# A change to a kernel

A Trainium2 kernel in raw Bass. Each change is traced through the code before it is run; then its result is given, and at the end why.

## The inputs

From the reference program:

~~~python
D_MODEL = 2048
BATCH = 1
SEQ = 256
DEPTH = 1
GRID_W = 64
CTX_LEN = 256
GLA_HEADS = 8
GLA_DK = 64
GLA_DV = 128
GLA_RANK = 16
GLA_TAU = 16.0
GLA_CHUNK = 64
DIFF_HEADS = 8
DIFF_DQK = 64
DIFF_DV = 128
D_FF = 5632
CONV_W = 3
Q_BLOCK = 128
ROPE_THETA = 10000.0
EPS = 1e-6
GLA_QK = GLA_HEADS * GLA_DK
GLA_V = GLA_HEADS * GLA_DV
DIFF_QK = DIFF_HEADS * 2 * DIFF_DQK
DIFF_V = DIFF_HEADS * DIFF_DV
IN_SIZES = [GLA_QK, GLA_QK, GLA_V, GLA_V, GLA_RANK, GLA_RANK, DIFF_QK, DIFF_QK, DIFF_V]
D_IN = sum(IN_SIZES)
IN_OFFSETS = [int(v) for v in np.cumsum(IN_SIZES)[:-1]]
MEM_LEN = 256
NEG_BIG = 1e9
MLA_HEADS = 8
MLA_NOPE = 128
MLA_ROPE = 64
MLA_V = 128
MLA_Q_RANK = 512
MLA_KV_RANK = 512
NSA_HEADS = 4
NSA_DK = 192
NSA_DV = 128
CMP_LEN = 32
CMP_STRIDE = 16
SLC_LEN = 64
SLC_TOPN = 16
WIN = 512
MEM_HEADS = 4
MEM_DH = 128
MLA_WIDTH = MLA_HEADS * MLA_V
NSA_WIDTH = NSA_HEADS * NSA_DV
MEM_WIDTH = MEM_HEADS * MEM_DH
MIX_WIDTH = MLA_WIDTH + NSA_WIDTH + MEM_WIDTH
def setup_inputs(seed=0):
    out = dict(first_inputs(seed))
    for name, value in second_inputs(seed + 1).items():
        if name != "x":
            out[name + "_2"] = value
    return out
def setup_inputs(seed=0):
    import zlib
    import numpy as np
    out = dict(_drawn_inputs(seed))
    spreads = {}
    factors = {'b_ada': 3.055,
     'norm1_w': 4.773,
     'b_a_f': 3.277,
     'b_a_b': 3.605,
     'gla_onorm_w': 8.0,
     'diff_qnorm_w': 8.0,
     'diff_knorm_w': 8.0,
     'lambda_q1': 6.512,
     'lambda_k1': 8.0,
     'lambda_q2': 6.924,
     'lambda_k2': 8.0,
     'diff_onorm_w': 8.0,
     'b_gate': 8.0,
     'norm2_w': 3.852,
     'conv_b': 8.0,
     'norm_g_2': 8.0,
     'q_norm_g_2': 8.0,
     'kv_norm_g_2': 8.0,
     'cmp_pe_k_2': 22.737,
     'cmp_pe_v_2': 64.0,
     'cmp_w1k_2': 5.479,
     'cmp_w2k_2': 5.324,
     'mem_norm_g_2': 8.0,
     'final_norm_g_2': 31.215}
    for name, (base, spread) in spreads.items():
        noise = np.random.default_rng([zlib.crc32(name.encode()), seed]).standard_normal(out[name].shape)
        drawn = base * np.exp(spread * noise) if base else spread * noise
        out[name] = __import__('jax').numpy.asarray(drawn.astype(out[name].dtype))
    for name, factor in factors.items():
        out[name] = (out[name] * factor).astype(out[name].dtype)
    return out
~~~

## The kernel

This version passes the check below. Parts that the changes do not touch are left out, as marked.

~~~python
import math
from contextlib import ExitStack
import numpy as np
import concourse.bass as bass
from concourse import mybir
F32 = mybir.dt.float32
F32R = mybir.dt.float32r
I32 = mybir.dt.int32
ACT = mybir.ActivationFunctionType
ALU = mybir.AluOpType
AXX = mybir.AxisListType.X
P = 128
T = 256
D = 2048
KD = D // P
EPS = 1e-6
DFF = 5632
KF = DFF // P
# ... lines 19 to 23 left out
NCMP = T // 16 - 1
# ... lines 25 to 50 left out
def shape_constants():
# ... lines 52 to 84 left out
    end = n * 16 + 31
# ... lines 86 to 94 left out
SLOT_WORDS = 1024
HALVES = 3
KFA = 24
EXTRA = [("ada0", "gk", [5120 + SLOT_WORDS * n for n in range(6)], None),
# ... lines 99 to 104 stand in the diff
ADA_COLS = [2048 * part + 512 * q for q in range(4) for part in (0, 1)]
ADA_COLS += [2048 * part + 512 * q for part in (3, 4, 2, 5) for q in range(4)]
KEYS_IN = {(3, 1): 0, (3, 5): 1, (5, 1): 2, (5, 5): 3, (7, 1): 4, (7, 4): 5}
KEYS_AFTER = {(3, 4): 0, (3, 7): 1, (5, 3): 2, (5, 6): 3, (7, 3): 4}
ROWS_BANK = [4, 0, 4, 6, 4, 6, 4, 6]
BANKS = {"ga": (0,)}
# ... lines 111 to 117 stand in the diff
               [f"o2{n}" for n in range(4)]):
# ... lines 119 to 124 stand in the diff
    n = rows // kp
    return [(w, row + r * kp, min(kt, n - r), kp, col, width) for r in range(0, n, kt)]
GLA_OUT, DIFF, MIX_STEPS = 30, 48, 96
class Stream:
    def __init__(self):
        self.chunks, self.job, self.kind, self.nth = [], {}, [], []
        self.counts = [0, 0, 0]
        self.sums_at, self.fold_at, self.keep_at = {}, {}, {}
        ada = {a: panel("w_ada", c, 512) for a, c in enumerate(ADA_COLS)}
# ... lines 134 to 141 left out
        self.beside([("gv0", panel("w_in", 1024, 512)), ("gv1", panel("w_in", 1536, 512)),
                     ("dk0", panel("w_in", 4128, 512)), ("dk1", panel("w_in", 4640, 512)),
                     ("dv0", panel("w_in", 5152, 512)), ("dv1", panel("w_in", 5664, 512))], ada, range(8, 16), 2, 3)
# ... lines 145 to 147 left out
            self.add(f"gate{n}", panel("w_gate", 512 * n, 512))
        self.beside([(f"pg{n}", panel("w_proj_gla", 512 * n, 512, rows=1024)) for n in range(4)]
# ... lines 150 to 156 stand in the diff
        for name, chunks in ups[KFA // 2:]:
            self.add(name, chunks)
# ... lines 159 to 162 left out
        jobs = [(name, panel("w_in_2", col, width, kt=min(8, SLOT_WORDS // width))) for name, col, width in IN2]
# ... lines 164 to 166 left out
        for n, (name, c) in enumerate((name, c) for name, chunks in jobs for c in chunks):
            self.add(name, [c])
            step = n - 2
# ... lines 170 to 185 left out
        for first, final, offsets, free in EXTRA:
# ... lines 187 to 190 left out
        for g in range(len(self.chunks)):
            s = min((n for n, (a, b, _, _) in enumerate(self.places) if a <= g < b),
                    key=lambda n: users[n][-1] if users[n] else -1)
# ... lines 194 to 198 left out
    def add(self, name, chunks, kind=0):
        for c in chunks:
            self.job.setdefault(name, []).append(len(self.chunks))
            self.chunks.append(c)
# ... lines 203 to 211 stand in the diff
            self.add(name, [c])
            s = self.counts[0] - 3
            for a, i in at.pop(n - 2, ()):
# ... lines 215 to 224 stand in the diff
            for b in BANKS[job]:
                turns[b] += 1
# ... lines 227 to 232 stand in the diff
        return ("weights_split", "plain_multiplied", "modulation_summed")[self.kind[g]], self.nth[g] + 1
    def done(self, name):
        g = self.job[name][-1]
        return ("split_multiplied", "plain_multiplied", "modulation_summed")[self.kind[g]], self.nth[g] + 1
M_CST = 0
M_VEC = M_CST + NCONST1
M_ADA = M_VEC + NVEC
M_CSIL = M_ADA + 192
# ... lines 241 to 246 left out
M_HL = M_RAW + SLOTS * SLOT_WORDS
M_X = M_HL + HALVES * 2 * SLOT_WORDS
M_Y = M_X + 4 * KD * T
M_END = M_Y + 22176 + 512
def build(nc, dram, out_dram, x_spill):
    st = Stream()
    ctx = ExitStack()
    with ctx:
        sems = {}
        def S(name):
            if name not in sems:
                sems[name] = ctx.enter_context(nc.semaphore(name))
            return sems[name]
# ... lines 260 to 270 left out
        def cut(flat, *shape):
            if len(shape) == 2:
                return flat.rearrange("p (a b) -> p a b", a=shape[0])
            if len(shape) == 3:
                return flat.rearrange("p (a b c) -> p a b c", a=shape[0], b=shape[1])
            if len(shape) == 4:
                return flat.rearrange("p (a b c d) -> p a b c d", a=shape[0], b=shape[1], c=shape[2])
            return flat
# ... lines 279 to 284 left out
        def bank(b, a=0, n=512):
            return psum[:, b * 512 + a:b * 512 + a + n]
        def banks(b, n=2):
            return psum[:, b * 512:(b + n) * 512]
        def C(name, parts=P):
# ... lines 290 to 293 left out
        def V(name, k=0, n=1):
            return vec[:, VROW[name] + k:VROW[name] + k + n]
        cst = area(M_CST, NCONST1)
        vec = area(M_VEC, NVEC)
        ada = area(M_ADA, 96, 2)
# ... lines 299 to 307 left out
        def half(g, part):
            w, row, kt, kp, col, width = st.chunks[g]
            at = M_HL + (st.nth[g] % HALVES) * 2 * SLOT_WORDS + part * SLOT_WORDS
            n = 2 if (w, col) == ("w_in_2", 1024) else 1
            return areaR(at, SLOT_WORDS)[0:kp, 0:kt * width * n].rearrange("p (k n) -> p k n", k=kt)
        def four_ranks(g):
            at = M_HL + (st.nth[g] % HALVES) * 2 * SLOT_WORDS
# ... lines 315 to 332 left out
        X, XR = area(M_X, 2, 2, KD, T), areaR(M_X, 2, 2, KD, T)
# ... lines 334 to 337 left out
        gv = Y(3072, 4, 1024)
# ... lines 339 to 376 left out
        ftap = [Y(11280 + 1024 * b, 4, T) for b in range(2)]
# ... lines 378 to 386 left out
        hidk, hidv = area(M_ADA, 2, 16), area(M_ADA + 32, 16)
        hexp, hsel = area(M_ADA + 48, 48), area(M_ADA + 96, NCMP)
        hrow = area(M_X + 6656, 320)
# ... lines 390 to 393 left out
        vcmp = area(M_CSIL + 48, P)
# ... lines 395 to 432 left out
        def _(pool):
            nvec = 0
            def rows_in(row, n, view):
                nonlocal nvec
                done = 0
# ... lines 438 to 465 left out
            for lv in range(9):
                buf = KQ[lv % 2][:, 1, :, :]
                if lv == 0:
                    for b in BANKS["gq"]:
                        pool.wait_ge(S(f"bank_emptied{b}"), st.before("gq")[1][b])
# ... lines 471 to 478 left out
            pool.wait_ge(S("split_multiplied"), st.done("pg3")[1])
# ... lines 480 to 482 left out
            pool.wait_ge(S("split_multiplied"), st.done("pd3")[1])
# ... lines 484 to 489 left out
            pool.wait_ge(S("g2_kept"), 4)
# ... lines 491 to 509 left out
        def keys_seen(kind, qt):
            return NCMP if kind == "cmp" else T if kind == "mem" else P * (qt + 1)
# ... lines 512 to 518 stand in the diff
                return nc.tensor.transpose(out, in_, C("ident", n)[:, 0:n])
            def gemm_chunk(job, q, products):
                g = st.job[job][q]
                first, final = q == 0, q == len(st.job[job]) - 1
                pe.wait_ge(S("weights_split"), st.nth[g] + 1)
                w, row, kt, kp, col, width = st.chunks[g]
                k0 = sum(st.chunks[x][2] for x in st.job[job][:q])
                hi, lo = half(g, 0), half(g, 1)
                todo = [products(k0 + k, hi[:, k, :], lo[:, k, :]) for k in range(kt)]
                tiles = len(todo[0])
                opened = set()
                for m in range(tiles):
# ... lines 531 to 542 stand in the diff
                        last.then_inc(S("tiles_done"), 1)
                last.then_inc(S("split_multiplied"), 1)
                if final:
                    for b in BANKS[job]:
                        turns[b] += 1
            def gemm(job, products, ready=None):
                for q in range(len(st.job[job])):
                    if ready:
                        ready(q)
                    gemm_chunk(job, q, products)
                    modulation(st.nth[st.job[job][q]])
                    next(side, None)
# ... lines 555 to 560 left out
            def both_rows(k, hi, lo):
                out = []
                for t in range(4):
                    a = [XR[:, t // 2, part, k, (t % 2) * P:(t % 2 + 1) * P] for part in range(2)]
                    out.append((2 * t, bank(t), [(a[0], hi), (a[1], hi), (a[0], lo)]))
                return out
            def features(s, act, width=512, m=P):
                def products(k, hi, lo):
                    a = [act[0][:, k, :], act[1][:, k, :]]
# ... lines 570 to 575 stand in the diff
                    out = []
                    for t in range(2):
                        a = [act[part][:, k, t * P:(t + 1) * P] for part in range(2)]
                        out.append((4 * s + 2 * t, bank(2 * s + t, 0, width), [(a[0], hi), (a[1], hi), (a[0], lo)]))
                    return out
# ... lines 581 to 598 left out
            def ada_fold(a):
                if a < 8:
                    pe.wait_ge(S("ada_rows_copied"), a + 1)
                else:
                    pe.wait_ge(S("modulation_summed"), st.done(f"ada{a}")[1])
# ... lines 604 to 614 left out
                else:
                    if a == 16:
                        pe.wait_ge(S("ada_kept"), 16)
# ... lines 618 to 623 stand in the diff
                if s in st.fold_at:
                    ada_fold(st.fold_at[s])
# ... lines 626 to 710 left out
            def key_norms():
                for g in range(4):
# ... lines 713 to 716 left out
                    for b in range(2):
                        end = mm(bank(6 + b), C("blk64"), qtmp[:, b * 512:b * 512 + 512], start=True, stop=True)
# ... lines 719 to 722 left out
                    for b in range(2):
                        end = mm(bank(6, b * T, T), C("rot16"), dk[:, 2 * g + b, 0, :], start=True, stop=True)
# ... lines 725 to 864 left out
            hL = parts_of(0)
# ... lines 866 to 886 left out
            def turn_unit(name, src, u, before):
                pe.wait_ge(S(f"{name}_scales_ready"), 1)
                if before + u >= 4:
                    pe.wait_ge(S("units_read"), before + u - 3)
# ... lines 891 to 900 left out
            def norm2_chunk(q):
                pe.wait_ge(S("norm2_ready"), q + 1)
                if q >= 1 and q + 3 < 8:
# ... lines 904 to 910 stand in the diff
            def hidden(first):
                def ready(q):
                    pe.wait_ge(S("ffn_hidden"), first + (2 * q + 1) // 4 + 1)
# ... lines 914 to 918 left out
            def mem_units():
                for _ in range(14):
                    yield
                pe.wait_ge(S("g2_kept"), 4)
# ... lines 923 to 962 left out
            def rotation(n):
                name = f"uq{n}" if n < 4 else "krope"
                b = BANKS[name][-1]
                pe.wait_ge(S(f"bank_emptied{b}"), st.before(name)[1][b])
# ... lines 967 to 1016 left out
            def turn_gates():
                for b in BANKS["kvw"]:
                    pe.wait_ge(S(f"bank_emptied{b}"), st.before("kvw")[1][b])
# ... lines 1020 to 1023 left out
            def second_block():
                for step in range(ATT + 60):
                    if step == 6:
                        pe.wait_ge(S("cmp_loaded"), 64)
                        for h in range(2):
# ... lines 1029 to 1035 stand in the diff
                        for v in range(2):
                            pe.wait_ge(S("low_squared"), v + 1)
                            for k in range(4):
                                last = mm(bank(4 + v, 0, T), C("ones"), lowsq[:, v, k, :], start=k == 0, stop=k == 3)
                            last.then_inc(S("low_summed"), 1)
                    if step == 43:
                        pe.wait_ge(S("cmp_rows_copied"), 2)
# ... lines 1043 to 1060 stand in the diff
                    if a == 11:
                        pe.wait_ge(S("nsa_gates_ready"), 1)
                    if 2 <= a < UNITS:
# ... lines 1064 to 1075 left out
            def window_pair(s):
                def products(k, hi, lo):
                    a = [hC[0][:, k, :], hC[1][:, k, :]]
                    out = [(4 * s, bank(2 * s, 0, T), three(a, hi[:, 256:384], lo[:, 256:384])),
                           (4 * s, bank(2 * s, T, T)[0:76, :], three(a, hi[:, 384:460], lo[:, 384:460]))]
                    for t in range(2):
                        x = [v[:, t * P:(t + 1) * P] for v in a]
                        out.append((4 * s + 2, bank(2 * s + 1, t * T, T),
                                    [(x[0], hi[:, 0:T]), (x[1], hi[:, 0:T]), (x[0], lo[:, 0:T])]))
                    return out
# ... lines 1086 to 1127 left out
        def _(act):
            A = nc.scalar.activation
            roots = 0
            side = iter(())
            def copy(out, in_, scale=1.0):
                return A(out, in_, ACT.Copy, scale=scale)
# ... lines 1134 to 1147 left out
            def filled(name, i):
                if i < len(BANKS[name]) - 1:
                    act.wait_ge(S("tiles_done"), st.before(name)[0] + i + 1)
                else:
                    act.wait_ge(S("split_multiplied"), st.done(name)[1])
                return bank(BANKS[name][i]), S(f"bank_emptied{BANKS[name][i]}")
# ... lines 1154 to 1308 left out
            def mixers():
# ... lines 1310 to 1321 left out
                for t in range(27, MIX_STEPS):
# ... lines 1323 to 1372 left out
                    if n in (36, 39):
                        b = n // 39
                        act.wait_ge(S("od_summed"), b + 1)
                        logs(tmp[:, 1024 * b:1024 * b + 1024], banks(4 + 2 * b), P).then_inc(S("od_logs"), 1)
# ... lines 1377 to 1380 left out
                    if n in (42, 43):
                        b = n - 42
                        act.wait_ge(S("heads_scaled"), b + 3)
                        copy(odR[0][:, 4 * b:4 * b + 4, :], dq[:, 4 * b:4 * b + 4, :]).then_inc(S("heads_rounded"), 1)
                    yield
            def columns_out(name):
                dst = gq if name == "gq" else (dq if name[1] == "q" else gr)[:, 4 * int(name[2]):4 * int(name[2]) + 4, :]
                for b in range(2):
                    src, emptied = filled(name, b)
                    copy(dst[:, 2 * b:2 * b + 2, :], cut(src, 2, T), 0.125 if name == "gq" else 1.0).then_inc(emptied, 1)
                act.drain()
            def gates_out(n):
# ... lines 1393 to 1396 left out
                for b in range(2):
                    src, emptied = filled(f"gate{n}", b)
                    for m in range(2):
                        f = 4 * n + 2 * b + m
                        last = A(X[:, 1, f // 16, f % 16, :], src[:, m * T:(m + 1) * T], ACT.Tanh, scale=0.5,
                                 bias=nbgate[:, f:f + 1])
# ... lines 1403 to 1436 left out
            def unit(name, u, dst, gain, bias=None):
                act.wait_ge(S(f"{name}_turned"), u + 1)
                for j in range(2):
# ... lines 1440 to 1443 left out
                    else:
                        last = A(dst[:, k, :], src, ACT.Identity, scale=gain(k), bias=bias(k))
                last.then_inc(S("units_read"), 1)
            def norm2_unit(u):
                unit("norm2", u, X[:, 0, 1, :, :], lambda k: amod[:, 2, k:k + 1], lambda k: ada[:, 48 + k, 0:1])
            rsqrt(small[:, 58:60])
# ... lines 1450 to 1474 stand in the diff
                    round_chunk(st.nth[g] + 2)
                    if i == 0 and q + 3 < 8:
                        norm2_unit(q + 3)
                    next(side, None)
                steps(f"uv{i}")
# ... lines 1480 to 1485 left out
            def mem_units():
                act.wait_ge(S("ffn_hidden"), KF // 4)
# ... lines 1488 to 1524 left out
            for b in range(2):
                src, emptied = filled("km", b)
                copy(km[:, 2 * b:2 * b + 2, :], cut(src, 2, T)).then_inc(emptied, 1)
            steps("vm")
            for t in range(2):
                src, emptied = filled("vm", t)
                copy(vm[:, t, :], src).then_inc(emptied, 1)
# ... lines 1532 to 1550 left out
            def second_block():
                for step in range(ATT + 60):
                    if step in (26, 30):
                        rsqrt(lowrs[:, step // 4 - 6, :])
                    if step == 42:
                        act.wait_ge(S("plain_multiplied"), st.done("cmpv")[1])
# ... lines 1557 to 1563 stand in the diff
                        exp2(a - 2)
                    if 0 <= a - 4 < UNITS:
                        copy2(a - 4)
                    if a >= 7 and a % 2 and a // 2 - 3 < len(OUTS):
                        p = a // 2 - 3
                        if OUT_LAST[p]:
                            act.wait_ge(S("out2_ready"), p + 1)
                            copy(out_tile(OUTS[p][1]), bank(7, OUT_SLOT[p] % 2 * T, T)).then_inc(S("out2_copied"), 1)
# ... lines 1572 to 1578 left out
            for name, _, width in IN2:
                steps(name)
                if name in ("cq", "ckv"):
                    v = int(name == "ckv")
                    for b in range(2):
# ... lines 1584 to 1587 left out
                        copy(low[:, v, 1, 2 * b:2 * b + 2, :], cut(src, 2, T)).then_inc(emptied, 1)
# ... lines 1589 to 1598 left out
                elif name == "kc":
                    src, emptied = filled(name, 0)
                    copy(kcT[0:96, :, :], cut(src[0:96, :], 2, T)).then_inc(emptied, 1)
                elif name in ("qn0", "qn1"):
                    n = int(name[2])
                    src, emptied = filled(name, 0)
                    copy(qn[:, 2 * n:2 * n + 2, :], cut(src, 2, T), NSA_SCALE).then_inc(emptied, 1)
                    src, emptied = filled(name, 1)
                    copy(qn[:, 4 + n, :], src[:, 0:T], NSA_SCALE).then_inc(emptied, 1)
                elif name in ("krope", "vc"):
                    src, emptied = filled(name, 0)
                    copy(kpe if name == "krope" else vcT, src[:, 0:T]).then_inc(emptied, 1)
                else:
                    for b in range(2):
                        src, emptied = filled(name, b)
                        copy(qm[:, 2 * b:2 * b + 2, :], cut(src, 2, T), MEM_SCALE).then_inc(emptied, 1)
            for n in range(4):
                steps(f"uq{n}")
                src, emptied = filled(f"uq{n}", 0)
                copy(mqn[:, 2 * n:2 * n + 2, :], cut(src, 2, T), MLA_SCALE).then_inc(emptied, 1)
                src, emptied = filled(f"uq{n}", 1)
                copy(mqr[:, n, :], src[:, 0:T], MLA_SCALE).then_inc(emptied, 1)
            for n in range(4):
                steps(f"ukv{n}")
                src, emptied = filled(f"ukv{n}", 0)
                copy(mkn[:, 2 * n:2 * n + 2, :], cut(src, 2, T)).then_inc(emptied, 1)
                src, emptied = filled(f"ukv{n}", 1)
                copy(mv[:, :, 256 * n:256 * n + 256], cut(src, 2, T)).then_inc(emptied, 1)
            for name, _, _ in ZJOBS:
                steps(name)
                for b in range(2):
                    src, emptied = filled(name, b)
                    m = 4 * int(name[1]) + 2 * b
                    A(z[:, m:m + 2, :], cut(src, 2, T), ACT.Tanh, scale=0.5).then_inc(S("z_tanh"), 1)
            for _ in side:
                pass
            for n in range(4):
# ... lines 1636 to 1639 left out
                for t in range(2):
                    b = BANKS[f"o2{n}"][t]
                    act.wait_ge(S(f"bank_emptied{b}"), st.before(f"o2{n}")[1][b])
# ... lines 1643 to 1651 left out
        def _(dve):
            v = nc.vector
            tt, ts, stt = v.tensor_tensor, v.tensor_scalar, v.scalar_tensor_tensor
# ... lines 1655 to 1675 left out
            def filled(name, i):
                if i < len(BANKS[name]) - 1:
                    dve.wait_ge(S("tiles_done"), st.before(name)[0] + i + 1)
                else:
                    dve.wait_ge(S("split_multiplied"), st.done(name)[1])
                return bank(BANKS[name][i]), S(f"bank_emptied{BANKS[name][i]}")
# ... lines 1682 to 1759 left out
            def split_tokens(q, r):
# ... lines 1761 to 1765 left out
                hi, lo = (XR[:, :, part, k:k + 2, :] for part in range(2))
# ... lines 1767 to 1849 left out
            def level_gaps(lv):
# ... lines 1851 to 1861 left out
                def halves(x):
                    x = x.rearrange("p a (n b) -> p a n b", b=2 * s)
                    return x[:, :, :, 0:s], x[:, :, :, s:2 * s]
# ... lines 1865 to 1991 left out
            for n in range(4):
                steps(f"pd{n}")
                for b in range(2):
                    f = 4 * n + 2 * b
                    src, emptied = filled(f"pd{n}", b)
                    stt(ptmp[b], X[:, 1, 1, f:f + 2, :], 1.0, cut(src, 2, T), ALU.add, ALU.mult).then_inc(emptied, 1)
# ... lines 1998 to 2000 left out
                    split_values(XR[:, 0, 0, f:f + 2, :], XR[:, 0, 1, f:f + 2, :], ptmp[b]).then_inc(S("merged"), 1)
            def add_rows(name, n, gain, kept):
                c = slice(512 * n, 512 * n + 512)
                for t in range(2):
# ... lines 2005 to 2007 left out
                    stt(otmp[:, 2 * (n % 2) + t, :], src, 0.5, gain[:, c], ALU.mult, ALU.mult).then_inc(emptied, 1)
# ... lines 2009 to 2027 left out
            def unit(name, u, before, lc):
                dve.wait_ge(S("units_read"), before + u + 1)
                hi, lo = (XR[:, lc, part, 2 * u:2 * u + 2, :] for part in range(2))
                split_values(hi, lo, X[:, lc, 1, 2 * u:2 * u + 2, :]).then_inc(S(f"{name}_ready"), 1)
            row_variance(48, 4, ("x1_squared", 8))
# ... lines 2033 to 2064 stand in the diff
                    if i > first and r == 4:
                        dve.drain()
                        tt(ftap[0], ftap[0], ftap[1], ALU.mult)
                    if i > first and r == 5:
                        dve.drain()
                        f = 4 * (i - 1) if i - 1 < KFA // 4 else 4 * (i - 1) - KFA
                        split_values(fR[0][:, f:f + 4, :], fR[1][:, f:f + 4, :], ftap[0]).then_inc(S("ffn_hidden"), 1)
# ... lines 2072 to 2127 left out
            def blocks():
# ... lines 2129 to 2135 left out
                for name in ("kc", "vc"):
                    b = BANKS[name][0]
                    dve.wait_ge(S(f"bank_emptied{b}"), st.before(name)[1][b])
                dve.drain()
                for a in range(2):
                    for h in range(3):
                        n = 96 if h < 2 else P
                        src = (kcT[0:96, h, :] if h < 2 else vcT).rearrange("p (n b) -> p b n", b=16)[:, :, a:a + NCMP]
# ... lines 2144 to 2150 stand in the diff
                dve.wait_ge(S("rope_rotated"), (n + 1) % 5 + 1)
                dst = mqr[:, n, :] if n < 4 else kpe
# ... lines 2153 to 2183 left out
            def norm2(u):
# ... lines 2185 to 2201 left out
                else:
                    ts(probs, probs, small[:, 80 + u % 4:81 + u % 4], None, ALU.mult).then_inc(S("probs2_ready"), 1)
            def second_block():
                for step in range(ATT + 60):
# ... lines 2206 to 2215 left out
                    if step in (25, 29):
                        n = step // 4 - 6
                        dve.wait_ge(S("low_summed"), n + 1)
                        variance(lowrs[:, n, :], bank(4 + n, 0, T), 512)
                    if step in (27, 31):
# ... lines 2221 to 2240 stand in the diff
                    if 0 <= a - 3 < UNITS:
                        norm2(a - 3)
                    if a == 2:
                        dve.wait_ge(S("consts2_loaded"), 16)
                        ts(causal, C("rel")[:, T:2 * T], -1e20, MASKED, ALU.is_lt, ALU.mult)
                    if a == 10:
                        dve.wait_ge(S("gates_turned"), 1)
                        ts(small[:, 88:112], bank(5, T, 24), 1.0, None, ALU.add).then_inc(S("nsa_gates_ready"), 1)
# ... lines 2249 to 2272 left out
            def mix_pair(p):
                dve.wait_ge(S("split_multiplied"), st.nth[st.job["z1"][p]] + 1)
# ... lines 2275 to 2277 left out
            for n, (name, _, _) in enumerate(ZJOBS):
# ... lines 2279 to 2286 left out
                for i in range(2):
# ... lines 2288 to 2291 left out
                    stt(x, x, 1.0, cut(bank(b), 2, T), ALU.add, ALU.mult).then_inc(S(f"bank_emptied{b}"), 1)
# ... lines 2293 to 2300 left out
            for n in range(4):
                steps(f"o2{n}")
                c = slice(512 * n, 512 * n + 512)
                for t in range(2):
                    src, emptied = filled(f"o2{n}", t)
                    stt(x1[:, t, c], src, 0.5, x1[:, t, c], ALU.mult, ALU.add).then_inc(emptied, 1)
# ... lines 2307 to 2312 left out
            for n in range(4):
                c = slice(512 * n, 512 * n + 512)
                ts(onat[:, 0, c], onat[:, 0, c], small[:, 58:59], None, ALU.mult).then_inc(S("out_scaled0"), 1)
# ... lines 2316 to 2338 left out
~~~

## The check

Each version is built for the chip and then run in the instruction-level simulator with its race detector on. The run must end, and the outputs must be finite and agree with the reference within bounds. A version can fail by a data race, a semaphore race, a deadlock, NaN or inf, wrong values, a read of memory that it has not written, or a refusal by the build. The simulator fills memory that was never written with NaN and refuses most reads of bytes that still belong to an earlier tile. The race detector takes semaphore waits and drains, with what follows from them, as order. Queue order serves between TensorE's matmuls and transposes, except in the row-tile case below; on another engine it does not order a compute instruction's write after an earlier compute instruction's read, whatever the distance. It also counts as data races, when nothing orders them, two engines on one PSUM bank and 32-partition quadrant, reads included; two matmuls from different row tiles of one tiling mode into one bank and quadrant; and two Pool instructions in which different Q7 cores both read or both write the same 16 partitions, the cores being counted from each operand's start partition. A wait on an engine's compute instruction covers its earlier compute instructions. Most reads of SBUF or PSUM bytes last written under another tensor's name are refused, padding included.

## Change 1, to the kernel above

~~~diff
--- before.py
+++ after.py
@@ -99,6 +99,8 @@
          ("gate7", "uv1", [18080, 19104, 21152], ("diff_pv_done", 8))]
 IN2 = [("kc", 2880, 192), ("vc", 3072, 128), ("cq", 0, 512), ("ckv", 512, 512), ("krope", 1024, 64), ("qm", 4364, 512),
        ("qn0", 2112, 384), ("qn1", 2496, 384), ("ks", 3200, 192), ("kvw", 3392, 460)]
+COMPRESSION_MULTIPLIED = {"folded": 1, "projected": 2}
+COMPRESSION_VALUES = {"blocks_ready": 1, "bounded": 2, "hidden": 3, "done": 4}
 O2_PAIRS = [6, 7, 4, 5, 0, 1, 2, 3]
 ZJOBS = [("z3", 4876, 512), ("z2", 3852, 512), ("z0", 1088, 512), ("z1", 1600, 512)]
 ATT = 52
@@ -111,7 +113,6 @@
 BANKS |= {name: (0, 1, 2, 3) for name in ("gk", "gv0", "gv1", "dk0", "dk1", "dv0", "dv1")}
 for _names in (["gq", "gr0", "gr1", "dq0", "dq1"] + [f"{k}{n}" for k, c in (("gate", 8), ("pg", 4), ("pd", 4), ("out", 4))
                                                       for n in range(c)],
-               [f"u{'gv'[v]}{i}" for i in range(KF // 4) for v in range(2)],
                [f"downa{n}" for n in range(4)], [f"downb{n}" for n in range(4)],
                ["km", "vm"] + [n for n, _, _ in IN2] + [f"{k}{n}" for k in ("uq", "ukv") for n in range(4)]
                + [n for n, _, _ in ZJOBS],
@@ -119,6 +120,8 @@
     for _n, _name in enumerate(_names):
         _s = _n % 2
         BANKS[_name] = (2 * _s, 2 * _s + 1)
+for _i in range(KF // 4):
+    BANKS[f"ug{_i}"], BANKS[f"uv{_i}"] = (0, 1, 2, 3), (4, 5, 6, 7)
 for _name in ("krope", "kc", "vc", "ks"):
     BANKS[_name] = BANKS[_name][:1]
 def panel(w, col, width, rows=D, row=0, kt=2, kp=P):
@@ -150,7 +153,7 @@
                     + [(f"pd{n}", panel("w_proj_diff", 512 * n, 512, rows=1024)) for n in range(4)]
                     + [(f"out{n}", panel("w_out", 512 * n, 512)) for n in range(4)], ada, range(16, 20), 15, 8)
         ups = [(f"u{'gv'[v]}{i}", panel("w_up", DFF * v + 512 * i, 512)) for i in range(KF // 4) for v in range(2)]
-        self.beside(ups[:KFA // 2], ada, range(20, 24), 5, 2, 14)
+        self.beside(ups[:KFA // 2], ada, range(20, 24), 5, 2, 14, (4, 5, 6))
         c = KFA * P
         for n in range(4):
             self.add(f"downa{n}", panel("w_down", 512 * n, 512, rows=c))
@@ -203,9 +206,9 @@
             self.kind.append(kind)
             self.nth.append(self.counts[kind])
             self.counts[kind] += 1
-    def beside(self, jobs, ada, parts, num, den, first=0):
+    def beside(self, jobs, ada, parts, num, den, first=0, quiet=None):
         todo = [(a, i) for a in parts for i in range(len(ada[a]))]
-        at = {}
+        at, base = {}, self.counts[0]
         for n, x in enumerate(todo):
             at.setdefault(first + n * num // den, []).append(x)
         for n, (name, c) in enumerate((name, c) for name, chunks in jobs for c in chunks):
@@ -215,10 +218,13 @@
                 self.sums_at.setdefault(s, []).append((a, i))
                 self.add(f"ada{a}", [ada[a][i]], 2)
                 if i == len(ada[a]) - 1:
-                    self.fold_at[s + 2] = self.keep_at[s + 3] = a
+                    f = s + 2
+                    while quiet and (f - base) % 16 not in quiet:
+                        f += 1
+                    self.fold_at[f] = self.keep_at[f + 1] = a
         assert not at
     def before(self, name):
-        tiles, turns = 0, [0] * 4
+        tiles, turns = 0, [0] * 8
         for job in self.job:
             if self.kind[self.job[job][0]]:
                 continue
@@ -227,6 +233,8 @@
             if job == name:
                 return tiles, turns
             tiles += len(BANKS[job]) - 1
+    def folded_before(self, s):
+        return [a for step, a in self.fold_at.items() if a >= 20 and step < s]
     def landed(self, g):
         return f"slot_loaded{self.teller[self.place[g]]}", 16 * self.loads[g]
     def released(self, g):
@@ -512,7 +520,7 @@
         @block.tensor
         def _(pe):
             mm = nc.tensor.matmul
-            turns = [0] * 4
+            turns = [0] * 8
             side = iter(())
             def transposed(out, in_):
                 n = in_.shape[0]
@@ -531,12 +539,17 @@
                     key = todo[0][m][0]
                     b = key // 2
                     if first and turns[b] and key not in opened:
-                        pe.wait_ge(S(f"bank_emptied{b}"), turns[b])
+                        if b == 5 and 20 in st.folded_before(st.nth[g]):
+                            pe.wait_ge(S("g2_kept"), len(st.folded_before(st.nth[g])))
+                        if b < 4:
+                            pe.wait_ge(S(f"bank_emptied{b}"), turns[b])
+                        else:
+                            pe.wait_ge(S("value_banks_emptied"), 4 * (turns[b] - 1) + b - 3)
                     for k in range(kt):
                         _, out, pairs = todo[k][m]
-                        for n, (lhsT, rhs) in enumerate(pairs):
+                        for n, (lhsT, rhs, *part) in enumerate(pairs):
                             end = final and k == kt - 1 and n == len(pairs) - 1
-                            last = mm(out, lhsT, rhs, start=first and key not in opened, stop=end,
+                            last = mm(part[0] if part else out, lhsT, rhs, start=first and key not in opened, stop=end,
                                       skip_group_check=True)
                             opened.add(key)
                     if final and m < tiles - 1 and todo[0][m + 1][0] // 2 != b:
@@ -570,6 +583,13 @@
                     return [(4 * s + 2 * (n // 2), bank(2 * s + n // 2, n % 2 * T, T)[0:min(m, width - c), :],
                              three(a, hi[:, c:min(c + m, width)], lo[:, c:min(c + m, width)]))
                             for n, c in enumerate(range(0, width, m))]
+                return products
+            def wide(first, act):
+                def products(k, hi, lo):
+                    return [(2 * b, cut(bank(b), 2, T),
+                             [(hi[:, m * P:(m + 1) * P], act[:, :, k, :]),
+                              (lo[:, m * P:(m + 1) * P], act[:, 0, k, :], bank(b, 0, T))])
+                            for m, b in enumerate(range(first, first + 4))]
                 return products
             def tokens(s, act, width=512):
                 def products(k, hi, lo):
@@ -618,6 +638,8 @@
                         pe.wait_ge(S("od_logs"), 2)
                     else:
                         pe.wait_ge(S("g1_kept" if a <= 20 else "g2_kept"), a - 16 if a <= 20 else a - 20)
+                    if turns[5]:
+                        pe.wait_ge(S("value_banks_emptied"), 4 * (turns[5] - 1) + 2)
                     last = mm(bank(5), C("ones"), sums, start=True, stop=True)
                 last.then_inc(S("ada_folded"), 1)
             def modulation(s):
@@ -904,7 +926,9 @@
                     turn_unit("norm2", x1T, q + 3, 0)
             def up(i):
                 for v in range(2):
-                    gemm(f"u{'gv'[v]}{i}", features(v, hL), norm2_chunk if (i, v) == (0, 0) else None)
+                    if (i, v) == (0, 1):
+                        pe.wait_ge(S("units_read"), 8)
+                    gemm(f"u{'gv'[v]}{i}", wide(4 * v, XR[:, 0, :, :, :]), norm2_chunk if (i, v) == (0, 0) else None)
             up(0)
             for i in range(1, KFA // 4):
                 up(i)
@@ -1029,7 +1053,7 @@
                             transposed(bank(4, 32 * h, 32)[0:96, :], pek[0:32, 96 * h:96 * h + 96])
                         transposed(bank(4, 64, 32), pev[0:32, :]).then_inc(S("pe_turned"), 1)
                     if step == 10:
-                        pe.wait_ge(S("cmp_blocks_ready"), 1)
+                        pe.wait_ge(S("compression_values"), COMPRESSION_VALUES["blocks_ready"])
                     if step in st.compress:
                         compress_chunk(*st.compress[step])
                     if step == 24:
@@ -1043,18 +1067,18 @@
                         pe.wait_ge(S("low_ready"), 2)
                         for m in range(2):
                             mm(bank(4, 16 * m, NCMP)[0:96, :], hrow[:, 96 * m:96 * m + 96], hsel, start=True, stop=True)
-                        mm(bank(5, 0, NCMP), hrow[:, 192:320], hsel, start=True, stop=True).then_inc(S("cmp_folded"), 1)
+                        mm(bank(5, 0, NCMP), hrow[:, 192:320], hsel, start=True, stop=True).then_inc(S("compression_multiplied"), 1)
                     if step == 48:
-                        pe.wait_ge(S("cmp_hidden"), 1)
+                        pe.wait_ge(S("compression_values"), COMPRESSION_VALUES["hidden"])
                         for m, n in ((0, P), (1, 64)):
                             for k in range(2):
                                 mm(bank(6, 16 * m, NCMP)[0:n, :], w2k[0:96, k, P * m:P * m + n],
                                    hidk[0:96, k, 0:NCMP], start=k == 0 and m == 0, stop=k == 1, skip_group_check=True)
                         mm(bank(7, 0, P)[0:NCMP, :], hidv[:, 0:NCMP], w2v, start=True, stop=True
-                           ).then_inc(S("cmp_projected"), 1)
+                           ).then_inc(S("compression_multiplied"), 1)
                     a = step - ATT
                     if a == 0:
-                        pe.wait_ge(S("cmp_done"), 1)
+                        pe.wait_ge(S("compression_values"), COMPRESSION_VALUES["done"])
                         pe.wait_ge(S("bank_emptied%d" % BANKS["qm"][1]), st.before("qm")[1][BANKS["qm"][1]])
                     if a in (12, 14, 16, 18, 20):
                         pe.wait_ge(S("rope_done"), a // 2 - 5)
@@ -1450,25 +1474,35 @@
             act.wait_ge(S("amod_ready"), 5)
             for u in range(3):
                 norm2_unit(u)
-            def centre(s, i, b):
+            def copy_halves(s, i):
                 if s == 0 and i:
                     act.wait_ge(S("ffn_hidden"), i)
-                src, emptied = filled(f"u{'gv'[s]}{i}", b)
+                for b in range(2):
+                    filled(f"u{'gv'[s]}{i}", 2 * b)
+                    filled(f"u{'gv'[s]}{i}", 2 * b + 1)
+                    copy(ftap[s][:, 2 * b:2 * b + 2, :], cut(banks(4 * s + 2 * b), 2, 2, T)[:, :, 1, :]
+                         ).then_inc(S("halves_copied"), 1)
+            def centre(s, i, b):
+                act.wait_ge(S("halves_added"), 4 * i + 2 * s + b + 1)
                 for m in (2 * b, 2 * b + 1):
                     f = KF * s + 4 * i + m
-                    last = A(ftap[s][:, m, :], src[:, m % 2 * T:(m % 2 + 1) * T], ACT.Identity, bias=V("conv_b", f),
+                    last = A(ftap[s][:, m, :], bank(4 * s + m, 0, T), ACT.Identity, bias=V("conv_b", f),
                              scale=V("conv_w", 2 * KF + f))
                 last.then_inc(S("taps_centred"), 1)
             def hidden_units(first, last):
                 for n in range(16 * (last - first) + 6):
                     i, r = first + n // 16, n % 16
-                    if r in (8, 9):
-                        centre(0, i, r - 8)
+                    if r == 8:
+                        copy_halves(0, i)
+                    if r in (9, 10):
+                        centre(0, i, r - 9)
                     if r == 12:
                         act.wait_ge(S("taps_added"), 2 * i + 1)
                         A(fsig, ftap[0], ACT.Tanh, scale=0.5).then_inc(S("ffn_tanh"), 1)
-                    if i > first and r in (0, 1):
-                        centre(1, i - 1, r)
+                    if i > first and r == 0:
+                        copy_halves(1, i - 1)
+                    if i > first and r in (1, 2):
+                        centre(1, i - 1, r - 1)
                     yield
             def up(i):
                 for q, g in enumerate(st.job[f"ug{i}"]):
@@ -1557,7 +1591,7 @@
                         copy(hrow[:, 0:192], bank(6, 256, 192)).then_inc(S("cmp_rows_copied"), 1)
                         copy(hrow[:, 192:320], bank(7, 256, P)).then_inc(S("cmp_rows_copied"), 1)
                     if step == 46:
-                        act.wait_ge(S("cmp_bounded"), 1)
+                        act.wait_ge(S("compression_values"), COMPRESSION_VALUES["bounded"])
                         A(hexp, hexp, ACT.Exp, scale=-1.0).then_inc(S("cmp_exps"), 1)
                     a = step - ATT
                     if 0 <= a - 2 < UNITS:
@@ -2033,32 +2067,40 @@
             row_scales("norm2", 58)
             for u in range(3):
                 unit("norm2", u, 0, 0)
+            def halves(s, i):
+                for b in range(2):
+                    dve.wait_ge(S("halves_copied"), 4 * i + 2 * s + b + 1)
+                    pair = cut(banks(4 * s + 2 * b), 2, 2, T)
+                    tt(pair[:, :, 0, :], pair[:, :, 0, :], ftap[s][:, 2 * b:2 * b + 2, :], ALU.add).then_inc(S("halves_added"), 1)
             def taps(s, i, b):
                 dve.wait_ge(S("taps_centred"), 4 * i + 2 * s + b + 1)
-                src = bank(2 * s + b)
                 for tap in (0, 2):
                     for m in (2 * b, 2 * b + 1):
                         f = KF * s + 4 * i + m
                         w = V("conv_w", 2 * KF * tap + f)
-                        u = src[:, m % 2 * T:m % 2 * T + T]
+                        u = bank(4 * s + m, 0, T)
                         y = ftap[s][:, m, :]
                         if tap == 0:
-                            last = stt(y[:, 1:T], u[:, 0:T - 1], w, y[:, 1:T], ALU.mult, ALU.add)
+                            stt(y[:, 1:T], u[:, 0:T - 1], w, y[:, 1:T], ALU.mult, ALU.add)
                         else:
-                            last = stt(y[:, 0:T - 1], u[:, 1:T], w, y[:, 0:T - 1], ALU.mult, ALU.add)
+                            stt(y[:, 0:T - 1], u[:, 1:T], w, y[:, 0:T - 1], ALU.mult, ALU.add
+                                ).then_inc(S("value_banks_emptied" if s else f"bank_emptied{m}"), 1)
                     if tap == 0:
                         dve.drain()
-                last.then_inc(S(f"bank_emptied{2 * s + b}"), 1)
                 dve.drain()
                 if b:
                     dve.sem_inc(S("taps_added"), 1)
             def hidden_units(first, last):
                 for n in range(16 * (last - first) + 6):
                     i, r = first + n // 16, n % 16
-                    if r in (9, 10):
-                        taps(0, i, r - 9)
-                    if i > first and r in (1, 2):
-                        taps(1, i - 1, r - 1)
+                    if r == 8:
+                        halves(0, i)
+                    if r in (10, 11):
+                        taps(0, i, r - 10)
+                    if i > first and r == 0:
+                        halves(1, i - 1)
+                    if i > first and r in (2, 3):
+                        taps(1, i - 1, r - 2)
                     if i > first and r == 3:
                         dve.wait_ge(S("ffn_tanh"), i)
                         stt(ftap[0], fsig, 1.0, ftap[0], ALU.add, ALU.mult)
@@ -2144,7 +2186,7 @@
                         dst = (kcp[0:96, h, :, :] if h < 2 else vcp)[:, 16 * a:16 * a + 16, :]
                         last = tt(dst, src, peT[0:n, h, 16 * a:16 * a + 16].unsqueeze(2).to_broadcast([n, 16, NCMP]),
                                   ALU.add)
-                last.then_inc(S("cmp_blocks_ready"), 1)
+                last.then_inc(S("compression_values"), 1)
             def two(flat):
                 return flat.rearrange("p (a b) -> p a b", a=2)[:, :, 0:NCMP]
             def rotation(n):
@@ -2221,20 +2263,20 @@
                         low_rank_norm(step // 4 - 6)
                     hk, hv = bank(4, 0, 32)[0:96, :], bank(5, 0, NCMP)
                     if step == 45:
-                        dve.wait_ge(S("cmp_folded"), 1)
+                        dve.wait_ge(S("compression_multiplied"), COMPRESSION_MULTIPLIED["folded"])
                         ts(two(hexp[0:96, 0:32]), two(hk), -87.0, None, ALU.max)
-                        ts(hexp[:, 32:32 + NCMP], hv, -87.0, None, ALU.max).then_inc(S("cmp_bounded"), 1)
+                        ts(hexp[:, 32:32 + NCMP], hv, -87.0, None, ALU.max).then_inc(S("compression_values"), 1)
                     if step == 47:
                         dve.wait_ge(S("cmp_exps"), 1)
                         plus_one_over(hexp)
                         tt(hidk[0:96, :, 0:NCMP], two(hexp[0:96, 0:32]), two(hk), ALU.mult)
-                        tt(hidv[:, 0:NCMP], hexp[:, 32:32 + NCMP], hv, ALU.mult).then_inc(S("cmp_hidden"), 1)
+                        tt(hidv[:, 0:NCMP], hexp[:, 32:32 + NCMP], hv, ALU.mult).then_inc(S("compression_values"), 1)
                     if step == 50:
-                        dve.wait_ge(S("cmp_projected"), 1)
+                        dve.wait_ge(S("compression_multiplied"), COMPRESSION_MULTIPLIED["projected"])
                         v.tensor_copy(kcmp[:, 0, 0:NCMP], bank(6, 0, NCMP))
                         for n in range(2):
                             v.tensor_copy(kcmp[64 * n:64 * n + 64, 1 + n, 0:NCMP], bank(6, 16, NCMP)[0:64, :])
-                        v.tensor_copy(vcmp[0:NCMP, :], bank(7, 0, P)[0:NCMP, :]).then_inc(S("cmp_done"), 1)
+                        v.tensor_copy(vcmp[0:NCMP, :], bank(7, 0, P)[0:NCMP, :]).then_inc(S("compression_values"), 1)
                     a = step - ATT
                     if 0 <= a - 1 < UNITS:
                         max2(a - 1)
~~~

### Trace

**Step 1: inventory.**
- Constants: two dicts name the counts of two merged compression semaphores.
- BANKS: `ug{i}` moves to banks 0–3 and `uv{i}` to 4–7. Before, the up jobs alternated between (0,1) and (2,3).
- `beside`: a `quiet` argument moves `fold_at`/`keep_at` for parts 20–23. `before` and PE `turns` grow to 8 entries. `folded_before` is new.
- `gemm_chunk`: waits on `g2_kept` and `value_banks_emptied`, plus an optional third element of a pair as its output.
- `wide`: new products over `XR[:, 0]`, N=512.
- `ada_fold`: a wait before bank 5 is written.
- `up` on PE: `units_read` 8 before uv0.
- ACT: `copy_halves` and a new `centre`; schedule moved.
- DVE: `halves`, new `taps`; schedule moved.
- Six `cmp_*` semaphores become `compression_values` and `compression_multiplied`.

**Step 2: `wide` operands.** `act[:, :, k, :]` is [128,2,256] and `cut(bank(b),2,T)` is the same shape, 512 fp32, one bank. lhsT is hi, 128 columns. The first matmul gives hi·a_hi in columns 0–255 and hi·a_lo in 256–511. The second adds lo·a_hi into `bank(b,0,T)`. All three old products are there, provided the two halves are summed later. The key is 2b, so `start` is true once per bank, on the full-width matmul; the narrow one accumulates on set bits. Under the PSUM rules of the Trainium skill that is a proper group.

**Step 3: counts.** Tiles = 4 with distinct banks, so the final chunk increments `tiles_done` three times and `split_multiplied` once. `before` adds `len(BANKS[job]) - 1` = 3, and `filled` waits `tiles_done` for i<3 and `split_multiplied` for i=3. These agree.

`bank_emptied{m}` gets one increment per i for m=0..3, and `turns[0..3]` rises once per ug job. For values, bank 4+m of trip i is emptied at 4i+m+1. PE waits `4*(turns[b]-1)+b-3`: uv1 bank 4 waits 1, bank 7 waits 4; uv10 bank 5 (turns 10) waits 38 = 4·9+2. Right.

**Step 4: the chain on a pair of banks.** ACT copies columns 256–511 of banks 4s+2b, 4s+2b+1 into `ftap[s]` after both are filled; DVE waits `halves_copied` 4i+2s+b+1 and adds in place; ACT `centre` waits `halves_added` with the same formula; DVE `taps` waits `taps_centred`. Trip 0: s0 uses 1,2 and s1 uses 3,4; trip 5: 21,22 and 23,24. Both engines emit s0 at r=8 and s1 at r=0 of the next trip, in that order. At any moment ACT and DVE are on different pairs, or ordered by a semaphore, so no bank conflict appears. The `tt` has one PSUM input and one SBUF input, with fp32 output to PSUM: legal.

**Step 5: is `ftap` overwritten too early?** `copy_halves(0,i)` waits `ffn_hidden` ≥ i, and DVE raises that to i after splitting trip i-1, which follows the product reading both ftaps. `copy_halves(1,i)` comes later on ACT. `centre` overwrites `ftap` only after `halves_added`, which covers DVE's read. At i=6 the wait is 6, reached in the tail. The tail's six steps include r=0..5: s1 copy at 0, centres 1,2, taps 2,3, product 4, split 5. Enough.

**Step 6: bank release inside `taps`.** The increment is now on each tap-2 `stt`. Does tap 0's read escape? A wait on a compute instruction covers the engine's earlier compute instructions, and a drain lies between the taps. PE can thus reuse bank m while DVE is on m+1, another bank.

**Step 7: bank 5 shared with the modulation fold.** Eight chunks per part, positions 14+5n//2. Part 20: last at 31, f=33, 33%16=1, moved to 36. Part 21: 51→53, 5 is quiet. Part 22: 71→73 (9), moved to 84. Part 23: 91→93 (13), moved to 100, keep 101. At 36, turns[5]=2, and the fold waits 4·1+2=6, emptied by DVE at n=34. At 84, turns 5, wait 18, DVE n=82. No cycle shows: ACT and DVE need only uv of the previous trip for those steps, already issued on PE.

Then uv must wait for the keep: uv2 starts at 40, `folded_before` = [20], waits `g2_kept` 1. uv3 (56): 2. uv5 (88): 3. uv6: 4. Part 20's fold itself waits `g1_kept` 4, so the counts line up.

**Step 8: fold 23 at 100 lies past the 96 up chunks.** The chunks that follow are downa0, twelve each. PE runs `modulation` in every `gemm` trip, so the fold is issued after downa0's fifth chunk; it waits 4·5+2=22, DVE n=98, inside the tail. Whether the engine that keeps handles 101 in downa0's steps is in left-out lines. `mem_units` on ACT waits `ffn_hidden` 11, so it belongs after the second half; the `g2_kept` 4 wait in PE's `mem_units` comes after 101.

**Step 9: the `sums` operand.** Part 23's summing begins at 74 while fold 22 is at 84; part 21's begins at 34 against fold 20 at 36. With one buffer this would clash. The older call with spacing 2/3 already starts a next part at 5 while the fold is at 6, and parts two apart stay ordered here (fold 20 at 36 before part 22's first sum at 54; fold 21 at 53 before 74). The buffer lines are left out, so this remains a residual risk.

**Step 10: first use of banks 4–7 by uv0.** turns is 0, so no emptied wait. The norm2 transposes precede; `units_read` 8 covers ACT's eight reads (KD/2 = 8 units, before = 0). ACT reaches unit 7 at q=4 of ug0, ahead of uv0. Part 19's fold was at relative chunk 60 of 64, kept at 61, before norm2.

After uv10, banks 4–7 go to later work: `mem_units` on PE yields 14 times, while downb0's last `hidden` wait (q=9) is 6+4+1=11 on `ffn_hidden`, following every tap. That assumes the generator starts with downb0, its start being unprinted.

**Step 11: progress.** DVE at 16i waits ACT at 16i, which has rounded chunk 16i+2 and waits for PE chunk 16i-1. DVE at r=8 waits ACT at r=8, needing chunk 7. uv of trip i opens at 16i+8, after taps at 16i+2,3; ug of i+1 opens after taps at r=10,11. No loop found.

**Step 12: compression semaphores.** `compression_values`: DVE alone increments, blocks 1, bounded 2, hidden 3, done 4; PE waits 1,3,4 and ACT 2. `compression_multiplied`: PE alone, 1 then 2. Each increment's predecessor is forced by the chain. Four names go and three come, so the number of semaphores does not grow.

**Step 13: weighing.** No fault is found in the printed lines. The riskiest new access is uv's write of bank 5 beside the fold, closed by the `g2_kept` wait of `len(st.folded_before(...))` and by the fold's `value_banks_emptied` wait. Left-out lines leave the delayed fold's `sums` buffer and the keep at 101 as residual risk, a hang or race if either is handled otherwise. The forecast is a pass.

Verdict before the run: it passes the check (chance of passing: 77 in 100).

### Result

The version passed the check. It also gave the right result on a Trainium2 chip.

## Why change 1 passed

A near version was refused by the build:

~~~text
AssertionError: tensor_tensor: in0 and in1 cannot both be in PSUM; an instruction reads at most one non-scalar input from PSUM (copy one to SBUF first)
  line 2111, in up: steps(f"uv{i}")
  line 1697, in steps: next(side, None)
  line 2086, in hidden_units: halves(0, i)
  line 2063, in halves: tt(pair[:, :, 0, :], pair[:, :, 0, :], pair[:, :, 1, :], ALU.add).then_inc(S("halves_added"), 1)
~~~

From that version to this one (the hunks that bear on the fault; 7 others are left out):

~~~diff
--- before.py
+++ after.py
@@ -1473,7 +1475,13 @@
             for u in range(3):
                 norm2_unit(u)
-            def centre(s, i, b):
+            def copy_halves(s, i):
                 if s == 0 and i:
                     act.wait_ge(S("ffn_hidden"), i)
+                for b in range(2):
+                    filled(f"u{'gv'[s]}{i}", 2 * b)
+                    filled(f"u{'gv'[s]}{i}", 2 * b + 1)
+                    copy(ftap[s][:, 2 * b:2 * b + 2, :], cut(banks(4 * s + 2 * b), 2, 2, T)[:, :, 1, :]
+                         ).then_inc(S("halves_copied"), 1)
+            def centre(s, i, b):
                 act.wait_ge(S("halves_added"), 4 * i + 2 * s + b + 1)
                 for m in (2 * b, 2 * b + 1):
@@ -1485,4 +1493,6 @@
                 for n in range(16 * (last - first) + 6):
                     i, r = first + n // 16, n % 16
+                    if r == 8:
+                        copy_halves(0, i)
                     if r in (9, 10):
                         centre(0, i, r - 9)
@@ -1490,4 +1500,6 @@
                         act.wait_ge(S("taps_added"), 2 * i + 1)
                         A(fsig, ftap[0], ACT.Tanh, scale=0.5).then_inc(S("ffn_tanh"), 1)
+                    if i > first and r == 0:
+                        copy_halves(1, i - 1)
                     if i > first and r in (1, 2):
                         centre(1, i - 1, r - 1)
@@ -2058,8 +2070,7 @@
             def halves(s, i):
                 for b in range(2):
-                    filled(f"u{'gv'[s]}{i}", 2 * b)
-                    filled(f"u{'gv'[s]}{i}", 2 * b + 1)
+                    dve.wait_ge(S("halves_copied"), 4 * i + 2 * s + b + 1)
                     pair = cut(banks(4 * s + 2 * b), 2, 2, T)
-                    tt(pair[:, :, 0, :], pair[:, :, 0, :], pair[:, :, 1, :], ALU.add).then_inc(S("halves_added"), 1)
+                    tt(pair[:, :, 0, :], pair[:, :, 0, :], ftap[s][:, 2 * b:2 * b + 2, :], ALU.add).then_inc(S("halves_added"), 1)
             def taps(s, i, b):
                 dve.wait_ge(S("taps_centred"), 4 * i + 2 * s + b + 1)
~~~

The easiest place to break was the sum of the two column halves that `wide` leaves in each bank: columns 0–255 and 256–511, all in PSUM. The near version added them with `tt(pair[:, :, 0, :], pair[:, :, 0, :], pair[:, :, 1, :], ALU.add)`, two tensor inputs from PSUM. The message names that call in `halves(0, i)` and states the rule: at most one non-scalar input from PSUM. The Trainium skill's PSUM page has the same limit and says the second input is read as zeros without an error, so the build refusal guards a real hazard; that version on a chip is not run.

This version has ACT copy columns 256–511 into `ftap[s]` (`copy_halves`, `halves_copied`), and DVE adds `pair[:, :, 0, :]` to that SBUF copy. DVE waits `4 * i + 2 * s + b + 1`, so the copy has landed. ACT's `centre` waits `halves_added` with the same formula before it overwrites `ftap[s]`, so the add has read it. The wait on `ffn_hidden` moved to the head of `copy_halves`, now the first writer of `ftap`, and keeps trip i's copy behind the previous trip's product and split.

The trace in hindsight. Step 4 decided it: "one PSUM input and one SBUF input", together with the two semaphores around the copy; step 5 closed the reuse of `ftap`.

One slip, in step 12: "Four names go and three come". Six `cmp_*` names go and nine come: `compression_values`, `compression_multiplied`, `value_banks_emptied`, `halves_copied`, `halves_added`, and `bank_emptied4` to `bank_emptied7`, which `S` allocates when ACT's `filled` is called for the uv jobs. The net is three more, so its conclusion that the number of semaphores does not grow falls too.

Steps 8, 9 and 10 leaned on left-out lines: the keep at 101, the `sums` buffer, and where PE's `mem_units` starts. The passing check shows no fault there on the simulated run. The recounted folds (36, 53, 84, 100) and waits (6, 18, 22, 38) hold.

To carry over. When a product is widened so that partial sums lie side by side in PSUM, check the VectorE instruction that adds them: at most one tensor input may be in PSUM. Then check that the SBUF copy is ordered against both its reader and the next writer of that buffer.
